# A change to a kernel

A Trainium2 kernel in Tile. Each change is traced through the code before it is run; then its result is given, and at the end why.

## The inputs

From the reference program:

~~~python
D_MODEL = 1024
BATCH = 1
SEQ = 1024
DEPTH = 2
CTX_LEN = 256
GRID_W = 64
N_EVEN = (DEPTH + 1) // 2
N_ODD = DEPTH // 2
NORM_EPS = 1e-6
F32 = jnp.float32
LRU_WIDTH = D_MODEL
LRU_HEADS = 8
LRU_HEAD_DIM = LRU_WIDTH // LRU_HEADS
LRU_CONV = 4
LRU_C = 8.0
S5_WIDTH = D_MODEL // 2
S5_GROUP = 16
S5_GROUPS = S5_WIDTH // S5_GROUP
S5_STATE = 64
S5_DT_MIN = 1e-3
S5_DT_MAX = 1e-1
EVEN_SPLITS = (LRU_WIDTH, 2 * LRU_WIDTH, 2 * LRU_WIDTH + S5_WIDTH)
EVEN_IN = 2 * LRU_WIDTH + 2 * S5_WIDTH
EVEN_MIX = LRU_WIDTH + S5_WIDTH
MLA_HEADS = 8
MLA_Q_RANK = 384
MLA_KV_RANK = 256
MLA_NOPE = 128
MLA_ROPE = 64
MLA_V = 128
MLA_WIDTH = MLA_HEADS * MLA_V
MLA_SPLITS = (MLA_Q_RANK, MLA_Q_RANK + MLA_KV_RANK, MLA_Q_RANK + MLA_KV_RANK + MLA_ROPE)
MLA_IN = MLA_Q_RANK + MLA_KV_RANK + MLA_ROPE + MLA_WIDTH
MLA_SCALE = 1.0 / math.sqrt(MLA_NOPE + MLA_ROPE)
ROPE_AXIS = MLA_ROPE // 2
ROPE_BASE = 10000.0
Q_BLOCK = 128
kernel_name = 'hybrid_rglru_s5_mla_prefix_dit'
~~~

The reference program's inputs, by name, type and shape:

~~~text
x: float32 [1, 1024, 1024]
c: float32 [1, 1024]
ctx: float32 [1, 256, 1024]
c_ctx: float32 [1024]
norm_g: float32 [2, 1024]
mod_w: float32 [2, 1024, 3072]
mod_b: float32 [2, 3072]
ev_w_in: float32 [1, 1024, 3072]
lru_conv_w: float32 [1, 4, 1024]
lru_conv_b: float32 [1, 1024]
lru_wr: float32 [1, 2, 8, 128, 128]
lru_br: float32 [1, 2, 1024]
lru_wi: float32 [1, 2, 8, 128, 128]
lru_bi: float32 [1, 2, 1024]
lru_lam: float32 [1, 2, 1024]
s5_lam_re: float32 [1, 2, 32, 64]
s5_lam_im: float32 [1, 2, 32, 64]
s5_log_dt: float32 [1, 2, 32, 64]
s5_b_re: float32 [1, 2, 32, 64, 16]
s5_b_im: float32 [1, 2, 32, 64, 16]
s5_c_re: float32 [1, 2, 32, 16, 64]
s5_c_im: float32 [1, 2, 32, 16, 64]
s5_d: float32 [1, 32, 16]
s5_glu_w: float32 [1, 512, 512]
s5_glu_b: float32 [1, 512]
ev_w_out: float32 [1, 1536, 1024]
mla_w_in: float32 [1, 1024, 1728]
mla_q_norm: float32 [1, 384]
mla_w_uq: float32 [1, 384, 1536]
mla_kv_norm: float32 [1, 256]
mla_w_ukv: float32 [1, 256, 2048]
mla_w_out: float32 [1, 1024, 1024]
final_g: float32 [1024]
~~~

## The kernel

This version passes the check below. Parts that the changes do not touch are left out, as marked.

~~~python
import math
from contextlib import ExitStack
import numpy as np
import concourse.bass as bass
import concourse.tile as tile
from concourse import mybir
F32 = mybir.dt.float32
F32R = mybir.dt.float32r
AF = mybir.ActivationFunctionType
ALU = mybir.AluOpType
PSUM = bass.MemoryType.PSUM
DRAM = bass.MemoryType.DRAM
NCTX, NLAT, NT = 256, 1024, 1280
BLK = ((0, 256), (256, 512), (768, 512))
SEG = ((0, 256, 1), (256, 1024, 0))
CH, NCH = 8, 160
EXT = NCH + 32
# ... lines 18 to 24 left out
EPS = 1e-6
SCALE = 1.0 / math.sqrt(192.0)
def shape_constants():
    ident = np.eye(128, dtype=np.float32)
# ... lines 29 to 35 left out
    kpow = np.stack([ang, mag], 1).astype(np.float32)
    c = np.arange(NCH)[None, :]
    tau = np.where(d == 0, c, np.where(c < 32, 31 - c, 191 - c)).astype(np.float32)
    e = np.arange(EXT)[None, :]
    mask = np.where(d == 0, e != 0, e != EXT - 1).astype(np.float32)
    dmask = np.zeros((4, 2, 16, 16), np.float32)
    dmask[:, 0] = np.eye(16)
    inv = np.float32(10000.0) ** (-np.arange(0, 32, 2, dtype=np.float32) / np.float32(32))
    t = np.arange(NLAT)
    row = (t // 64).astype(np.float32)[:, None] * inv
    col = (t % 64).astype(np.float32)[:, None] * inv
    cosr, sinr = [], []
    for a in (row, col):
        cosr += [np.cos(a).T, np.cos(a).T]
        sinr += [-np.sin(a).T, np.sin(a).T]
# ... lines 51 to 57 stand in the diff
def lay_out(x, c, ctx, c_ctx, norm_g, mod_w, mod_b, ev_w_in, lru_conv_w, lru_conv_b, lru_wr, lru_br,
            lru_wi, lru_bi, lru_lam, s5_lam_re, s5_lam_im, s5_log_dt, s5_b_re, s5_b_im, s5_c_re, s5_c_im,
            s5_d, s5_glu_w, s5_glu_b, ev_w_out, mla_w_in, mla_q_norm, mla_w_uq, mla_kv_norm, mla_w_ukv,
            mla_w_out, final_g):
    def chan(a):
        return a.reshape(*a.shape[:-1], -1, 128)
    def wtiles(w, n=128):
        k, m = w.shape
# ... lines 66 to 77 left out
    out["w_in"] = wtiles(ev_w_in[0])
# ... lines 79 to 104 left out
class Kernel:
    def __init__(self, ctx, tc, t):
        self.tc, self.nc, self.t = tc, tc.nc, t
# ... lines 108 to 116 stand in the diff
    def big(self, shape=(128, NT), dtype=F32, name="b"):
        self.n += 1
        return self.slots.tile(list(shape), dtype, name=f"{name}_{self.n}", tag="big", bufs=self.nslots)
# ... lines 120 to 127 stand in the diff
        hi = pool.tile(shape, F32R, name=f"{tag}_hi_{self.n}", tag=tag + "h", bufs=bufs)
        nc.scalar.copy(hi, raw)
        lo = pool.tile(shape, F32R, name=f"{tag}_lo_{self.n}", tag=tag + "l", bufs=bufs)
        nc.vector.tensor_sub(lo, raw, hi.bitcast(F32))
        return hi, lo
    def weights(self, src, k, n=128):
        nc = self.nc
        self.n += 1
        raw = self.wp.tile([128, k, n], F32, name=f"wraw_{self.n}", tag="wraw", bufs=2)
        nc.sync.dma_start(raw, src)
        return self.split(raw, self.wp, "w", 2, [128, k, n])
    def mm3(self, out, w, x, start, stop):
        mm = self.nc.tensor.matmul
        mm(out, w[0], x[0], start=start, stop=False)
        mm(out, w[0], x[1], start=False, stop=False)
        mm(out, w[1], x[0], start=False, stop=stop)
    def load_const(self):
        nc, t = self.nc, self.t
        def ld(name):
            a = self.const.tile(list(t[name].shape), F32, name=f"c_{name}", tag=f"c_{name}")
# ... lines 148 to 156 stand in the diff
        self.ones = c.tile([128, 128], F32, name="ones")
        nc.vector.memset(self.ones, 1.0)
        self.eps = c.tile([128, 1], F32, name="eps")
        nc.vector.memset(self.eps, EPS)
        self.half_pi = c.tile([128, 1], F32, name="half_pi")
        nc.vector.memset(self.half_pi, math.pi / 2)
# ... lines 163 to 198 stand in the diff
        LR, LI, LD = self.s5p[:, 0], self.s5p[:, 1], self.s5p[:, 2]
        sm = sp.tile([128, 12, 32], F32, name="s5small")
        dt, lr, th, n_, u, den, nr, fr, fi, x1, x2 = (sm[:, i] for i in range(11))
        self.s5_rho = c.tile([128, 32], F32, name="s5rho")
        self.s5_u8 = c.tile([128, 32], F32, name="s5u8")
        nc.scalar.activation(dt, LD, AF.Exp)
        tt(lr, LR, dt, ALU.mult)
        tt(th, LI, dt, ALU.mult)
        ts(n_, th, INV_2PI, MAGIC, ALU.mult, ALU.add)
        ts(n_, n_, -MAGIC, None, ALU.add)
        stt(u, n_, -C1, th, ALU.mult, ALU.add)
        stt(u, n_, -C2, u, ALU.mult, ALU.add)
# ... lines 211 to 220 stand in the diff
        nc.vector.tensor_copy(self.s5_u8, v[:, :, 18])
        sn = sp.tile([128, 32, NP], F32, name="s5sin")
        hs = sp.tile([128, 32, NP], F32, name="s5half")
        nc.scalar.activation(sn, v, AF.Sin, scale=TWO_PI)
        nc.scalar.activation(hs, v, AF.Sin, scale=ONE_PI)
        tt(hs, hs, hs, ALU.mult)
        ts(hs, hs, -2.0, 1.0, ALU.mult, ALU.add)
        tt(w, bc(lr, NP), kk(1), ALU.mult)
        nc.scalar.activation(w, w, AF.Exp)
# ... lines 230 to 253 left out
        tmp = sp.tile([128, 2, 32, 16], F32, name="s5tmp", tag="pad", bufs=2)
# ... lines 255 to 272 left out
        p4 = lambda a: a.unsqueeze(3).to_broadcast([128, 8, a.shape[2], 16])
        for ch in range(4):
            g0 = 8 * ch
            gs = slice(g0, g0 + 8)
            for k in range(2):
                V = self.big([128, 8, 8, 16], name="s5V")
                x = self.big([128, 8, 8, 16], name="s5x")
                pr, pi = p4(Pre[:, gs, 0:8]), p4(Pim[:, gs, 0:8])
                tt(V, pr, b4(bb[:, k, gs], 8), ALU.mult)
# ... lines 282 to 288 stand in the diff
                    nc.scalar.copy(st, pt)
                    b0 = (g0 + 4 * q) // 2
                    nc.gpsimd.dma_start(scr[b0:b0 + 2, :, k].rearrange("b p g n -> p b g n"),
                                        st.rearrange("p (b g) n -> p b g n", b=2))
            Cs = []
            for k in range(2):
                C = self.big([128, 8, 9, 16], name="s5C")
                x = self.big([128, 8, 9, 16], name="s5x")
                pr, pi = p4(Pre[:, gs, 8:17]), p4(Pim[:, gs, 8:17])
                tt(C, pr, b4(ccp[:, k, gs], 9), ALU.mult)
                tt(x, pi, b4(ccp[:, 1 - k, gs], 9), ALU.mult)
                if k == 0:
                    tt(C, C, x, ALU.subtract)
                else:
                    stt(C, C, -1.0, x, ALU.mult, ALU.subtract)
                for b in range(4):
                    nc.gpsimd.dma_start(scr[g0 // 2 + b, :, 2 + k],
# ... lines 306 to 312 stand in the diff
                    for k in range(2):
                        C = Cs[k][:, 4 * q + g4].rearrange("p m h -> p (m h)")
                        nc.tensor.matmul(o[:, 16:144], pads[k][:, g], C[:, 16:144], start=(k == 0), stop=(k == 1))
# ... lines 316 to 319 left out
                nc.scalar.copy(Kt[:, Q], pk)
                stt(Kt[:, Q, 0:16], self.dmask, self.s5d[:, Q:Q + 1], Kt[:, Q, 0:16], ALU.mult, ALU.add)
        dst = scr[:, :, 4].rearrange("(q b) p g n -> p q b g n", b=2)
        for j in range(8):
            for g4 in range(4):
                d = dst[16 * j:16 * j + 16, :, g4 // 2, g4 % 2]
                nc.gpsimd.dma_start(d[:, :, 16 * j:128], Kt[32 * g4:32 * g4 + 16, :, 0:(8 - j) * 16])
                if j:
# ... lines 328 to 380 stand in the diff
        nc.scalar.activation(e, e, AF.Exp, scale=-1.0)
        ts(s, e, 2.0, None, ALU.add)
        nc.vector.reciprocal(s, s)
        tt(s, s, e, ALU.mult)
        tt(s2, s, s, ALU.mult)
        ts(q, s2, 1.0 / 17, 1.0 / 15, ALU.mult, ALU.add)
        for k in (13, 11, 9, 7, 5, 3, 1):
            tt(q, q, s2, ALU.mult)
            ts(q, q, 1.0 / k, None, ALU.add)
# ... lines 390 to 392 left out
        self.lru_s = self.const.tile([128, 2, 8, 2], F32, name="lrus")
        ts(self.lru_s[:, 0], q, -8.0, None, ALU.mult)
        ts(self.lru_s[:, 1], q, 4.0, None, ALU.mult)
    def head_in(self, h):
        nc = self.nc
        x = self.big([128, NT], name="xa")
        u = self.big([128, NT], name="u")
        cw = lambda k: self.lru[:, h, k:k + 1]
# ... lines 401 to 429 stand in the diff
                for s, z in BLK:
                    p = self.bank([128, z], "g", 3)
                    self.mm3(p, (gw[0][:, q], gw[1][:, q]), tuple(a[:, s:s + z] for a in us), True, True)
                    k = 7 + 2 * d + q
                    nc.scalar.activation(o[:, s:s + z], p, AF.Sigmoid, bias=self.lru[:, h, k:k + 1])
            ri.append((r, i))
        ab = []
        for d in range(2):
            r, i = ri[d]
            a = self.big([128, NT], name="a")
            nc.scalar.activation(a, r, AF.Exp, scale=self.lru_s[:, 0, h, d:d + 1])
            nc.scalar.activation(r, r, AF.Tanh, scale=self.lru_s[:, 1, h, d:d + 1])
            ab.append(a)
        for d in range(2):
            nc.scalar.activation(ri[d][0], ri[d][0], AF.Sqrt)
        hs = []
        for d in range(2):
            (r, i), a = ri[d], ab[d]
            nc.vector.tensor_mul(i, i, u)
            stt(i, a, 1.0, i, ALU.add, ALU.mult)
            nc.vector.tensor_mul(i, i, r)
            if d == 0:
                scan(r, a, i, 0.0, ALU.mult, ALU.add)
            else:
                rv = lambda v, s, z: v[:, s:s + z][:, ::-1]
# ... lines 455 to 462 stand in the diff
        tt, ts, scan = nc.vector.tensor_tensor, nc.vector.tensor_scalar, nc.vector.tensor_tensor_scan
        def tl(shape, tag, bufs=1):
            return sp.tile(shape, F32, name=f"{tag}_{b}", tag=tag, bufs=bufs)
        w = tl([128, 5, 2, 128], "s5wt", 2)
        nc.sync.dma_start(w, self.s5scr[b])
        U = tl([128, 2, NCH], "U", 2)
        for g in range(2):
            c0 = (2 * b + g) * 16
# ... lines 471 to 482 left out
        nc.scalar.activation(cos, cos, AF.Sin, scale=-TWO_PI, bias=self.half_pi)
        rho = tl([128, 2, 2, EXT], "rho")
        for g in range(2):
            nc.scalar.activation(rho[:, :, g], self.mask.unsqueeze(1).to_broadcast([128, 2, EXT]), AF.Copy,
                                 scale=self.s5_rho[:, 2 * b + g:2 * b + g + 1])
# ... lines 488 to 512 left out
        tt(R, R, t2, ALU.add)
        p = self.bank([128, 2, NCH], "s5", 2)
# ... lines 515 to 518 left out
        y = tl([128, 2, NCH], "y")
        nc.scalar.copy(y, p)
# ... lines 521 to 549 stand in the diff
                p = self.bank([128, z], "g", 3)
                for kt in range(4):
                    self.mm3(p, (w[0][:, kt], w[1][:, kt]), (ys[kt][1][:, s:s + z], ys[kt][2][:, s:s + z]), kt == 0, kt == 3)
# ... lines 553 to 560 stand in the diff
        nc.scalar.copy(hi, m)
        lo = alloc([128, width], F32R, name="lo")
        nc.vector.tensor_sub(lo, m, hi.bitcast(F32))
# ... lines 564 to 615 stand in the diff
            nc.sync.dma_start(xr, self.t["xT"][dt])
            for (s, z), i in zip(BLK, (1, 0, 0)):
                p = self.bank([128, z], "mm", 3)
# ... lines 619 to 625 stand in the diff
            else:
# ... lines 627 to 639 stand in the diff
        for dt in range(8):
            al = self.big if dt < 3 else self.far
            hi = al([128, NT + 2], F32R, name="n1hi")
            lo = al([128, NT + 2], F32R, name="n1lo")
# ... lines 644 to 655 stand in the diff
    def proj1(self, nt, lat):
        nc = self.nc
        w = self.weights(self.t["mla_in"][nt], 8)
        n = NLAT if lat else NT
        o = self.big([128, n], name="pr")
        bias = self.wp.tile([128, 2], F32, name=f"bias{nt}", tag="bias", bufs=4)
        off = NCTX if lat else 0
        if lat:
            blocks = [(256 + 342 * i, 342) for i in range(3)]
        else:
            blocks = [(0, 258), (258, 512), (770, 512)]
        for s, z in blocks:
# ... lines 668 to 670 left out
            if s <= 256 < s + z:
                nc.vector.tensor_copy(bias, p[:, 256 - s:258 - s])
            for a, b in ((s, min(s + z, 256)), (max(s, 258), s + z)):
                if a < b:
                    t0 = a - (2 if a >= 258 else 0)
                    nc.vector.tensor_mul(o[:, t0 - off:t0 - off + b - a], p[:, a - s:b - s], self.rstd1[:, t0:t0 + b - a])
        return o, bias
    def low_rank(self, nts, lat, g0):
# ... lines 679 to 701 stand in the diff
        nc = self.nc
        sw = self.big([128, NLAT], name="sw")
        nc.vector.stream_shuffle(sw, src[:, s:s + NLAT], [(i + 16) % 32 for i in range(32)])
        nc.vector.tensor_mul(sw, sw, self.rope_t[1])
        nc.vector.tensor_mul(dst[:, s:s + NLAT], src[:, s:s + NLAT], self.rope_t[0])
        nc.vector.tensor_add(dst[:, s:s + NLAT], dst[:, s:s + NLAT], sw)
    def layer1(self):
        nc, tc = self.nc, self.tc
        self.norm1()
        self.rope_t = []
        for i in range(2):
            r = self.big([128, NLAT], name="rope")
            nc.sync.dma_start(r, self.t["rope"][:, i])
            self.rope_t.append(r)
        self.gdr = self.dram.tile([8, 128, NLAT], F32, name="gdr")
        kr, bias = self.proj1(0, False)
        for s, z, i in ((0, NCTX, 0), (NCTX, NLAT, 1)):
            nc.vector.tensor_scalar(kr[:, s:s + z], kr[:, s:s + z], bias[:, i:i + 1], None, ALU.add)
        self.rope(kr, kr, NCTX)
        self.kr = self.split_big(kr)
        self.ckv = self.low_rank((1, 2), False, 27)
        self.cq = self.low_rank((3, 4, 5), True, 24)
        for h in range(8):
            g, bias = self.proj1(6 + h, True)
            nc.scalar.activation(g, g, AF.Silu, bias=bias[:, 1:2])
            nc.gpsimd.dma_start(self.gdr[h], g)
        self.queries()
    def make_q(self, nt):
        w = self.weights(self.t["w_uq"][nt], 3)
        for s in (0, 512):
            p = self.bank([128, 512], "mm", 3)
            for kt in range(3):
                self.mm3(p, (w[0][:, kt], w[1][:, kt]), tuple(a[:, s:s + 512] for a in self.cq[kt]), kt == 0, kt == 2)
            yield slice(s, s + 512), p
    def queries(self):
        nc = self.nc
        self.qdr = self.dram.tile([8, 128, 2, NLAT], F32R, name="qdr")
        self.qrdr = self.dram.tile([8, 128, NLAT], F32R, name="qrdr")
        for pr in range(4):
            q = self.big([128, NLAT], name="qr")
            for e, p in self.make_q(8 + pr):
                nc.scalar.copy(q[:, e], p)
            self.rope(q, q, 0)
            hi, lo = self.split_big(q, NLAT)
            for r in range(2):
                d = self.qrdr[2 * pr + r]
                own, other = slice(64 * r, 64 * r + 64), slice(64 - 64 * r, 128 - 64 * r)
                nc.gpsimd.dma_start(d[own], hi[own])
                nc.gpsimd.dma_start(d[other], lo[own])
# ... lines 751 to 757 left out
    def load_q(self, h):
# ... lines 759 to 765 left out
        sg = self.big([128, NLAT], name="sgl")
# ... lines 767 to 792 left out
    def attention(self):
        nc = self.nc
        self.rslots.release()
        self.at = self.pool("at", "right")
        self.odr = self.dram.tile([8, 128, NLAT], F32, name="odr")
        units = [(h, p) for h in range(8) for p in range(NLAT // 256)]
        st = {}
        mm = nc.tensor.matmul
        def products(u, e, d, s, z):
            h, p_ = u
            k, q, qr, _, _ = st[h]
            hb = 64 * (h % 2)
            c0 = 256 * p_ + 128 * e
# ... lines 806 to 811 left out
        class Rows:
# ... lines 813 to 816 left out
            def lat(r, n):
# ... lines 818 to 861 left out
        def finish(u, pv):
            h, p_ = u
            _, _, _, sg, o = st[h]
            cs = slice(256 * p_, 256 * p_ + 256)
# ... lines 866 to 868 left out
        with self.tc.manual_schedule():
# ... lines 870 to 878 left out
            kk, fs = self.make_k(0)
# ... lines 880 to 882 left out
            prev = None
            for n in range(len(units) + 1):
                u = units[n] if n < len(units) else None
                if u and u[0] < 7:
                    h, nxt = u[0] + 1, u[0] // 2 + 1
                    if u[1] == 0:
                        nq = self.load_q(h)
                        nk, fs = self.make_k(h)
# ... lines 891 to 958 left out
                if u:
                    prev = (u, (r0, r1), late_)
        self.at.release()
    def out1(self):
        nc = self.nc
        self.rslots = self.pool("D", "right")
        os = []
        for h in range(8):
            o = self.big([128, NLAT], name="o")
# ... lines 968 to 997 stand in the diff
def program(tc, t, upto=None):
# ... lines 999 to 1005 stand in the diff
    import concourse.bacc as bacc
    from concourse.bass_utils import run_bass_kernel_spmd
    arrays = lay_out(**{k: np.asarray(v) for k, v in inputs.items()})
    nc = bacc.Bacc("TRN2", target_bir_lowering=False, num_devices=1)
    t = {k: nc.dram_tensor(f"in_{k}", a.shape, F32, kind="ExternalInput").ap() for k, a in arrays.items()}
    t["out"] = nc.dram_tensor("out_xT", (8, 128, NLAT), F32, kind="ExternalOutput").ap()
# ... lines 1012 to 1015 left out
~~~

## The check

Each version is built for the chip and then run in the instruction-level simulator with its race detector on. The run must end, and the outputs must be finite and agree with the reference within bounds. A version can fail by a data race, a semaphore race, a deadlock, NaN or inf, wrong values, a read of memory that it has not written, or a refusal by the build. The simulator fills memory that was never written with NaN and refuses most reads of bytes that still belong to an earlier tile. Tile gives a tile its slot at its first write; tiles of one tag take their slots in the order in which the code first writes them, while other ready work may be reordered; a deadlock over slots is found when the kernel is built.

## Change 1, to the kernel above

~~~diff
--- before.py
+++ after.py
@@ -51,7 +51,7 @@
     cosr, sinr = np.concatenate(cosr, 0), np.concatenate(sinr, 0)
     rope = np.stack([np.concatenate([cosr, cosr], 0), np.concatenate([sinr, sinr], 0)], 1)
     return {
-        "ident": ident, "kpow": kpow, "tau": tau, "mask": mask,
+        "ident": ident, "sel": np.tile(np.eye(32, 2, dtype=np.float32), (4, 1)), "kpow": kpow, "tau": tau, "mask": mask,
         "dmask": dmask.reshape(128, 16), "rope": rope.astype(np.float32),
     }
 ROPE_ORDER = np.concatenate([np.arange(0, 16), np.arange(32, 48), np.arange(16, 32), np.arange(48, 64)])
@@ -108,9 +108,8 @@
         self.const = ctx.enter_context(tc.tile_pool(name="const", bufs=1))
         self.dram = ctx.enter_context(tc.tile_pool(name="dram", bufs=1, space=DRAM))
         self.n = 0
-    def pool(self, name, side="left", space=None):
-        kw = {"space": space} if space else {"side": side}
-        return self.tc.alloc_tile_pool(name=name, bufs=1, **kw)
+    def pool(self, name, side="left"):
+        return self.tc.alloc_tile_pool(name=name, bufs=1, side=side, reuse_waits="tile")
     def tl(self, pool, shape, tag, bufs, dtype=F32):
         self.n += 1
         return pool.tile(shape, dtype, name=f"{tag}_{self.n}", tag=tag, bufs=bufs)
@@ -120,8 +119,16 @@
     def far(self, shape=(128, NT), dtype=F32, name="f"):
         self.n += 1
         return self.rslots.tile(list(shape), dtype, name=f"{name}_{self.n}", tag="far", bufs=16)
+    def bslot(self, shape=(128, NT), dtype=F32, name="s"):
+        self.n += 1
+        return self.bp.tile(list(shape), dtype, name=f"{name}_{self.n}", tag="b", bufs=7)
     def bank(self, shape, tag, bufs):
-        return self.tl(self.ps, shape, tag, bufs)
+        n = math.prod(shape[1:])
+        p = self.tl(self.ps, [128, 512], tag, bufs)[:, 0:n]
+        if len(shape) == 2:
+            return p
+        names = "abc"[:len(shape) - 1]
+        return p.rearrange(f"p ({' '.join(names)}) -> p {' '.join(names)}", **dict(zip(names, shape[1:])))
     def split(self, raw, pool, tag, bufs, shape):
         nc = self.nc
         self.n += 1
@@ -148,9 +155,9 @@
             nc.sync.dma_start(a, t[name])
             return a
         self.cT = ld("cT")
-        self.mod_b, self.gains = ld("mod_b"), ld("gains")
         self.s5p = ld("s5p")
-        self.kpow, self.tau, self.mask = ld("kpow"), ld("tau"), ld("mask")
+        self.tau, self.mask = ld("tau"), ld("mask")
+        self.sel, self.mod_b, self.gains = ld("sel"), ld("mod_b"), ld("gains")
         self.ident = ld("ident")
         self.lru, self.dmask, self.s5d = ld("lru"), ld("dmask"), ld("s5d")
         c = self.const
@@ -163,36 +170,67 @@
         self.cs = c.tile([128, 8, 32], F32, name="cs")
         nc.vector.memset(self.cs, 0.0)
         nc.scalar.activation(self.cs[:, :, 0:2], self.cT, AF.Silu)
-    def modulate(self, parts, out):
+        self.gneg = c.tile([128, 29], F32, name="gneg")
+        nc.vector.tensor_scalar(self.gneg, self.gains[:, 0:29], -1.0, None, ALU.mult)
+        self.mod = {}
+        for layer, part in ((0, 0), (0, 1), (0, 2), (1, 0), (1, 1), (1, 2)):
+            self.mod[layer, part] = c.tile([128, 2, 8], F32, name=f"mod{layer}{part}")
+    def mod_load(self, runs, alloc):
         nc, t = self.nc, self.t
-        pm = self.bank([128, 512], "s5", 2)
+        tiles = []
+        for j in range(4):
+            m = alloc([128, 2, 512], name="mw")
+            c0 = 0
+            for layer, part, k0, nk in runs:
+                a = part * 1024 + 128 * k0
+                nc.sync.dma_start(m[:, :, c0:c0 + 128 * nk],
+                                  t["mod_w"][layer, 256 * j:256 * j + 256, a:a + 128 * nk].rearrange("(a p) c -> p a c", a=2))
+                c0 += 128 * nk
+            tiles.append(m)
+        return tiles
+    def mod_unit(self, runs, tiles, alloc, tag="s5", bufs=2):
+        nc = self.nc
+        pm = self.bank([128, 512], tag, bufs)
         for kt in range(8):
-            for q, (layer, part) in enumerate(parts):
-                mw = self.big([128, 1024], name="mw")
-                nc.sync.dma_start(mw, t["mod_w"][layer, kt * 128:(kt + 1) * 128, part * 1024:(part + 1) * 1024])
-                for s in range(2):
-                    b = 2 * q + s
-                    nc.tensor.matmul(pm[32 * b:32 * b + 32, :], self.cs[:, kt, :], mw[:, s * 512:(s + 1) * 512],
-                                     start=(kt == 0), stop=(kt == 7))
-        row = self.big([128, 512], name="mrow")
+            g = 32 * (kt % 4)
+            nc.tensor.matmul(pm[g:g + 32, :], self.cs[:, kt, :], tiles[kt // 2][:, kt % 2], start=(kt < 4), stop=(kt >= 4))
+        row = alloc([128, 512], name="mrow")
         nc.vector.tensor_copy(row, pm)
-        pt = self.bank([128, 4, 4, 32], "s5", 2)
+        pt = self.bank([128, 4, 2], tag, bufs)
         for cc in range(4):
-            nc.tensor.transpose(pt[:, cc].rearrange("p b i -> p (b i)"), row[:, cc * 128:(cc + 1) * 128], self.ident)
-        for q, (layer, part) in enumerate(parts):
-            bias = self.mod_b[:, layer, part].rearrange("p (b cc) -> p cc b", b=2)
+            nc.tensor.matmul(pt[:, cc], row[:, 128 * cc:128 * cc + 128], self.sel, start=True, stop=True)
+        c0 = 0
+        for layer, part, k0, nk in runs:
             for i in range(2):
-                nc.vector.tensor_add(out[q][:, i].rearrange("p (b cc) -> p cc b", b=2),
-                                     pt[:, :, 2 * q:2 * q + 2, i], bias)
-    def norm_scale(self, mod_sc, layer):
-        g = self.gains[:, 8 * layer:8 * layer + 8]
+                nc.vector.tensor_add(self.mod[layer, part][:, i, k0:k0 + nk], pt[:, c0:c0 + nk, i],
+                                     self.mod_b[:, layer, part, k0:k0 + nk])
+            c0 += nk
+    def norm_scale(self, layer, k0, nk):
+        sc = self.mod[layer, 1]
+        g = self.gneg[:, 8 * layer + k0:8 * layer + k0 + nk]
         for i in range(2):
-            self.nc.vector.scalar_tensor_tensor(mod_sc[:, i], mod_sc[:, i], 1.0, g, ALU.add, ALU.mult)
-    def rstd_from(self, banks, out, n, off=0):
-        nc = self.nc
+            self.nc.vector.scalar_tensor_tensor(sc[:, i, k0:k0 + nk], sc[:, i, k0:k0 + nk], 1.0, g, ALU.add, ALU.mult)
+    def neg_rstd(self, banks, tmp, n):
+        nc = self.nc
+        r, t, u = tmp
         for ps, s, z in banks:
-            nc.scalar.activation(out[:, s:s + z], ps[:, 0:z], AF.Sqrt, bias=self.eps, scale=1.0 / n)
-        nc.vector.reciprocal(out, out)
+            e = slice(s, s + z)
+            nc.scalar.activation(r[:, e], ps, AF.Ln, bias=self.eps, scale=1.0 / n)
+        for ps, s, z in banks:
+            e = slice(s, s + z)
+            nc.scalar.activation(r[:, e], r[:, e], AF.Exp, scale=-0.5)
+            nc.scalar.activation(t[:, e], r[:, e], AF.Square, scale=math.sqrt(0.5 / n))
+            nc.vector.scalar_tensor_tensor(u[:, e], ps, n * EPS, t[:, e], ALU.add, ALU.mult)
+            nc.vector.scalar_tensor_tensor(u[:, e], u[:, e], -1.5, r[:, e], ALU.add, ALU.mult)
+        return u
+    def column_sums(self, acc, n=NT, tag="g", bufs=3):
+        blocks = BLK if n == NT else [(s, min(512, n - s)) for s in range(0, n, 512)]
+        banks = []
+        for s, z in blocks:
+            p = self.bank([128, z], tag, bufs)
+            self.nc.tensor.matmul(p, self.ones, acc[:, s:s + z], start=True, stop=True)
+            banks.append((p, s, z))
+        return banks
     def s5_setup(self):
         nc, t, c, sp = self.nc, self.t, self.const, self.sp
         tt, ts, stt = nc.vector.tensor_tensor, nc.vector.tensor_scalar, nc.vector.scalar_tensor_tensor
@@ -211,10 +249,12 @@
         stt(u, n_, -C3, u, ALU.mult, ALU.add)
         ts(u, u, INV_2PI, None, ALU.mult)
         NP = 19
-        v = sp.tile([128, 32, NP], F32, name="s5v")
-        w = sp.tile([128, 32, NP], F32, name="s5w")
+        v = sp.tile([128, 32, NP], F32, name="s5v", tag="st", bufs=2)
+        w = sp.tile([128, 32, NP], F32, name="s5w", tag="st", bufs=2)
         bc = lambda a, k: a.unsqueeze(2).to_broadcast([128, 32, k])
-        kk = lambda i: self.kpow[:, i].unsqueeze(1).to_broadcast([128, 32, NP])
+        kpow = sp.tile([128, 2, NP], F32, name="s5k")
+        nc.sync.dma_start(kpow, t["kpow"])
+        kk = lambda i: kpow[:, i].unsqueeze(1).to_broadcast([128, 32, NP])
         tt(v, bc(u, NP), kk(0), ALU.mult)
         ts(w, v, MAGIC, -MAGIC, ALU.add, ALU.add)
         tt(v, v, w, ALU.subtract)
@@ -282,7 +322,7 @@
                 tt(x, pi, b4(bb[:, 1 - k, gs], 8), ALU.mult)
                 tt(V, V, x, ALU.subtract if k == 0 else ALU.add)
                 for q in range(2):
-                    pt = self.bank([128, 4, 128], "mm", 3)
+                    pt = self.bank([128, 4, 128], "s5", 2)
                     for g in range(4):
                         nc.tensor.transpose(pt[:, g], V[:, 4 * q + g].rearrange("p j h -> p (j h)"), self.ident)
                     st = sp.tile([128, 4, 128], F32, name=f"s5st{ch}{k}{q}", tag="st", bufs=2)
@@ -306,7 +346,7 @@
                                         C[:, 2 * b:2 * b + 2, 1:9].rearrange("p g m h -> p g (m h)"))
                 Cs.append(C)
             for q in range(2):
-                pk = self.bank([128, 144], "g", 3)
+                pk = self.bank([128, 144], "s5", 2)
                 for g4 in range(4):
                     g = g0 + 4 * q + g4
                     o = pk[32 * g4:32 * g4 + 32]
@@ -328,53 +368,78 @@
                     nc.gpsimd.dma_start(d[:, :, 0:16 * j], Kt[32 * g4 + 16:32 * g4 + 32, :, (9 - j) * 16:144])
     def norm0(self):
         nc, t = self.nc, self.t
-        self.sh0 = self.const.tile([128, 2, 8], F32, name="sh0")
-        self.sc0 = self.const.tile([128, 2, 8], F32, name="sc0")
         xt = []
         for kt in range(8):
             x = self.big([128, NT], name="xT")
             nc.sync.dma_start(x, t["xT"][kt])
             xt.append(x)
-        self.modulate(((0, 0), (0, 1)), (self.sh0, self.sc0))
-        self.norm_scale(self.sc0, 0)
-        st = [self.bank([128, z], "g", 3) for _, z in BLK]
-        for kt in range(8):
+        runs = [((0, 0, 2 * u, 2), (0, 1, 2 * u, 2)) for u in range(4)]
+        mw = [self.mod_load(r, self.far) for r in runs]
+        acc = self.big([128, NT], name="acc0")
+        nc.scalar.activation(acc, xt[0], AF.Square)
+        for kt in range(1, 8):
             sq = self.big([128, NT], name="sq")
             nc.scalar.activation(sq, xt[kt], AF.Square)
-            for (s, z), p in zip(BLK, st):
-                nc.tensor.matmul(p, self.ones, sq[:, s:s + z], start=(kt == 0), stop=(kt == 7))
-        rstd = self.big([128, NT], name="rstd0")
-        self.rstd_from([(p, s, z) for (s, z), p in zip(BLK, st)], rstd, 1024)
+            nc.vector.tensor_add(acc, acc, sq)
+        banks = self.column_sums(acc)
+        rstd = self.neg_rstd(banks, [self.big(name="rs0") for _ in range(3)], 1024)
         self.n0 = []
-        for kt in range(8):
-            x = xt[kt]
-            hi = self.far(dtype=F32R, name="n0hi")
-            lo = self.far(dtype=F32R, name="n0lo")
-            for s, z, i in SEG:
-                e = slice(s, s + z)
-                nc.vector.scalar_tensor_tensor(x[:, e], x[:, e], self.sc0[:, i, kt:kt + 1], rstd[:, e], ALU.mult, ALU.mult)
-                sh = self.sh0[:, i, kt:kt + 1]
-                nc.scalar.activation(hi[:, e], x[:, e], AF.Identity, bias=sh)
-                nc.vector.scalar_tensor_tensor(lo[:, e], x[:, e], sh, hi.bitcast(F32)[:, e], ALU.add, ALU.subtract)
-            self.n0.append((hi, lo))
-    def w_in(self, nt, evac, tag="mm"):
-        w = self.weights(self.t["w_in"][nt], 8)
-        for s, z in BLK:
-            p = self.bank([128, z], tag, 3)
+        sh, sc = self.mod[0, 0], self.mod[0, 1]
+        for u in range(4):
+            self.mod_unit(runs[u], mw[u], self.row)
+            self.norm_scale(0, 2 * u, 2)
+            for kt in (2 * u, 2 * u + 1):
+                x = xt[kt]
+                hi = self.far(dtype=F32R, name="n0hi")
+                lo = self.far(dtype=F32R, name="n0lo")
+                for s, z, i in SEG:
+                    e = slice(s, s + z)
+                    nc.vector.scalar_tensor_tensor(x[:, e], x[:, e], sc[:, i, kt:kt + 1], rstd[:, e], ALU.mult, ALU.mult)
+                    b = sh[:, i, kt:kt + 1]
+                    nc.scalar.activation(hi[:, e], x[:, e], AF.Identity, bias=b)
+                    nc.vector.scalar_tensor_tensor(lo[:, e], x[:, e], b, hi.bitcast(F32)[:, e], ALU.add, ALU.subtract)
+                self.n0.append((hi, lo))
+    def row(self, shape, name):
+        return self.tl(self.const, shape, name, 1)
+    def w_in(self, nts, evacs):
+        ws = [self.weights(self.t["w_in"][nt], 8) for nt in nts]
+        ps = [[self.bank([128, z], tag, 3) for _, z in BLK] for tag, _ in zip(("mm", "g"), nts)]
+        def part(w, p, b, kt):
+            s, z = BLK[b]
+            self.mm3(p[b], (w[0][:, kt], w[1][:, kt]), tuple(a[:, s:s + z] for a in self.n0[kt]), kt == 0, kt == 7)
+        if len(nts) == 1:
+            for b in range(3):
+                for kt in range(8):
+                    part(ws[0], ps[0], b, kt)
+        else:
             for kt in range(8):
-                self.mm3(p, (w[0][:, kt], w[1][:, kt]), tuple(a[:, s:s + z] for a in self.n0[kt]), kt == 0, kt == 7)
-            evac(p, s, z)
-    def ub(self, i):
-        nc = self.nc
-        u = self.big([128, CH, NCH], name="uT")
-        def evac(p, s, z):
-            nc.scalar.copy(u[:, :, s // CH:(s + z) // CH], p.rearrange("p (c j) -> p j c", j=CH))
-        self.w_in(16 + i, evac, "mm" if i % 2 == 0 else "g")
-        nc.gpsimd.dma_start(self.udr[128 * i:128 * i + 128], u)
+                for w, p in zip(ws, ps):
+                    for b in range(3):
+                        part(w, p, b, kt)
+        for evac, p in zip(evacs, ps):
+            for b, (s, z) in enumerate(BLK):
+                evac(p[b], s, z)
+    def raw_in(self, nts, outs, chunked):
+        nc = self.nc
+        evacs, tiles = [], []
+        for _ in nts:
+            if chunked:
+                o = self.big([128, CH, NCH], name="raw")
+                def evac(p, s, z, o=o):
+                    nc.scalar.copy(o[:, :, s // CH:(s + z) // CH], p.rearrange("p (c j) -> p j c", j=CH))
+            else:
+                o = self.big([128, NT], name="raw")
+                def evac(p, s, z, o=o):
+                    nc.scalar.copy(o[:, s:s + z], p)
+            evacs.append(evac)
+            tiles.append(o)
+        self.w_in(nts, evacs)
+        for o, d in zip(tiles, outs):
+            nc.gpsimd.dma_start(d, o)
     def lru_prep(self):
         nc = self.nc
         lam = self.lru[:, :, 5:7]
-        sp = self.const.tile([128, 4, 8, 2], F32, name="lrusp")
+        sp = self.big([128, 4, 8, 2], name="lrusp")
         e, s, s2, q = (sp[:, i] for i in range(4))
         tt, ts, stt = nc.vector.tensor_tensor, nc.vector.tensor_scalar, nc.vector.scalar_tensor_tensor
         nc.scalar.activation(e, lam, AF.Abs)
@@ -401,29 +466,21 @@
         def evac(p, s, z):
             nc.scalar.copy(x[:, s:s + z], p)
             nc.scalar.activation(u[:, s:s + z], p, AF.Identity, bias=cw(4), scale=cw(2))
-        self.w_in(h, evac)
+        self.w_in((h,), (evac,))
         stt = nc.vector.scalar_tensor_tensor
         for s, z, _ in SEG:
             for k, d in ((0, -2), (1, -1), (3, 1)):
                 a, b = s + max(0, -d), s + z - max(0, d)
                 stt(u[:, a:b], x[:, a + d:b + d], cw(k), u[:, a:b], ALU.mult, ALU.add)
-        uh = self.big([128, NT], F32R, name="uh")
-        nc.scalar.copy(uh, u)
-        ul = self.big([128, NT], F32R, name="ul")
-        nc.vector.tensor_sub(ul, u, uh.bitcast(F32))
-        sg = self.big([128, NT], name="sg")
-        def evac_g(p, s, z):
-            nc.scalar.activation(sg[:, s:s + z], p, AF.Silu)
-        self.w_in(8 + h, evac_g)
-        return u, (uh, ul), sg
-    def head_mix(self, h, u, us, sg):
+        return u, self.split_big(u)
+    def head_mix(self, h, u, us):
         nc = self.nc
         stt, scan = nc.vector.scalar_tensor_tensor, nc.vector.tensor_tensor_scan
         ri = []
         for d in range(2):
-            raw = self.tl(self.sp, [128, 2, 128], "gwraw", 3)
+            raw = self.tl(self.gp, [128, 2, 128], "gwraw", 2)
             nc.sync.dma_start(raw, self.t["gate_w"][h, :, 2 * d:2 * d + 2])
-            gw = self.split(raw, self.sp, "gw", 3, [128, 2, 128])
+            gw = self.split(raw, self.gp, "gw", 2, [128, 2, 128])
             r = self.big([128, NT], name="r")
             i = self.big([128, NT], name="i")
             for q, o in ((0, r), (1, i)):
@@ -455,8 +512,7 @@
                 scan(rv(r, 0, NCTX), rv(a, 0, NCTX), rv(i, 0, NCTX), 0.0, ALU.mult, ALU.add)
                 scan(rv(r, NCTX, NLAT), rv(a, NCTX, NLAT), rv(i, NCTX, NLAT), r[:, 0:1], ALU.mult, ALU.add)
             hs.append(r)
-        nc.vector.tensor_add(hs[0], hs[0], hs[1])
-        nc.vector.tensor_mul(hs[0], hs[0], sg)
+        nc.gpsimd.tensor_add(hs[0], hs[0], hs[1])
         nc.gpsimd.dma_start(self.mixdr[h], hs[0])
     def s5_batch(self, b):
         nc, sp = self.nc, self.sp
@@ -521,29 +577,18 @@
         for g in range(2):
             c0 = (2 * b + g) * 16
             nc.gpsimd.dma_start(self.ydr[c0:c0 + 16].rearrange("h j c -> j h c"), y[:, g])
-    def s5_gate(self):
-        nc = self.nc
-        sgb = []
-        for i in range(4):
-            s_ = self.big([128, CH, NCH], name="sgb")
-            def evac(p, s, z, s_=s_):
-                nc.scalar.activation(s_[:, :, s // CH:(s + z) // CH], p.rearrange("p (c j) -> p j c", j=CH), AF.Silu)
-            self.w_in(20 + i, evac)
-            sgb.append(s_)
-        return sgb
-    def s5_out(self, sgb):
+    def s5_out(self):
         nc = self.nc
         ys = []
         for i in range(4):
-            y = self.big([128, NT], name="yg")
+            y = self.far([128, NT], name="yg")
             nc.sync.dma_start(y, self.ydr[128 * i:128 * i + 128].rearrange("p j c -> p (j c)"))
             nc.scalar.activation(y, y, AF.Gelu_apprx_tanh)
-            yh = self.big([128, NT], F32R, name="yh")
-            nc.scalar.copy(yh, y)
-            yl = self.big([128, NT], F32R, name="yl")
-            nc.vector.tensor_sub(yl, y, yh.bitcast(F32))
-            ys.append((y, yh, yl))
+            ys.append((y, *self.split_big(y, alloc=self.far)))
         for i in range(4):
+            gb = self.big([128, CH, NCH], name="gb")
+            nc.sync.dma_start(gb, self.gbdr[128 * i:128 * i + 128])
+            nc.scalar.activation(gb, gb, AF.Silu)
             w = self.weights(self.t["glu_w"][i], 4)
             g = self.big([128, NT], name="glu")
             for s, z in BLK:
@@ -553,8 +598,16 @@
                 nc.scalar.activation(g[:, s:s + z], p, AF.Sigmoid, bias=self.gains[:, 29 + i:30 + i])
             nc.vector.tensor_mul(g, g, ys[i][0])
             m = self.big([128, NT], name="mixb")
-            nc.vector.tensor_mul(m.rearrange("p (c j) -> p j c", j=CH), g.rearrange("p (j c) -> p j c", j=CH), sgb[i])
-            self.mix[8 + i] = self.split_big(m)
+            nc.vector.tensor_mul(m.rearrange("p (c j) -> p j c", j=CH), g.rearrange("p (j c) -> p j c", j=CH), gb)
+            self.mix[8 + i] = self.split_big(m, alloc=self.bslot if i < 3 else self.big)
+    def mix_a(self, h):
+        nc = self.nc
+        m, g = self.big(name="mixa"), self.big(name="ga")
+        nc.sync.dma_start(m, self.mixdr[h])
+        nc.sync.dma_start(g, self.gadr[h])
+        nc.scalar.activation(g, g, AF.Silu)
+        nc.vector.tensor_mul(m, m, g)
+        self.mix[h] = self.split_big(m, alloc=self.big if h in (2, 3) else self.far)
     def split_big(self, m, width=NT, alloc=None):
         nc, alloc = self.nc, alloc or self.big
         hi = alloc([128, width], F32R, name="hi")
@@ -564,52 +617,55 @@
         return hi, lo
     def layer0(self):
         nc, tc = self.nc, self.tc
-        self.udr = self.dram.tile([512, CH, NCH], F32, name="udr")
-        self.ydr = self.dram.tile([512, CH, NCH], F32, name="ydr")
-        self.mixdr = self.dram.tile([8, 128, NT], F32, name="mixdr")
-        self.x1dr = self.dram.tile([8, 128, NT], F32, name="x1dr")
+        dr = lambda name, shape: self.dram.tile(shape, F32, name=name)
+        self.udr, self.ydr, self.gbdr = (dr(n, [512, CH, NCH]) for n in ("udr", "ydr", "gbdr"))
+        self.mixdr, self.gadr, self.x1dr = (dr(n, [8, 128, NT]) for n in ("mixdr", "gadr", "x1dr"))
         self.slots, self.nslots = self.pool("L"), 11
         self.wp = self.pool("wp", "right")
         self.rslots = self.pool("n0", "right")
         self.norm0()
+        self.gp = self.pool("gw")
+        self.sp = self.pool("setup")
+        urows = lambda d, i: d[128 * i:128 * i + 128]
+        self.raw_in((16, 17), [urows(self.udr, i) for i in (0, 1)], True)
         self.lru_prep()
-        self.sp = self.pool("setup")
+        heads = {0: self.head_in(0)}
         self.s5_setup()
+        self.raw_in((18, 19), [urows(self.udr, i) for i in (2, 3)], True)
         self.sp.release()
         self.sp = self.pool("sp")
-        for i in range(4):
-            self.ub(i)
-        prev = None
         for h in range(8):
-            cur = self.head_in(h)
-            if prev is not None:
-                self.head_mix(h - 1, *prev)
+            if h < 7:
+                heads[h + 1] = self.head_in(h + 1)
+            self.head_mix(h, *heads.pop(h))
             self.s5_batch(2 * h)
             self.s5_batch(2 * h + 1)
-            prev = cur
-        self.head_mix(7, *prev)
+            if h == 0:
+                gate = [((0, 2, 4 * u, 4),) for u in range(2)]
+                for r in gate:
+                    self.mod_unit(r, self.mod_load(r, self.big), self.row)
+        for i in range(4):
+            self.raw_in((20 + i,), [urows(self.gbdr, i)], True)
+        for h in range(8):
+            self.raw_in((8 + h,), [self.gadr[h]], False)
         self.sp.release()
+        self.gp.release()
+        self.bp = self.pool("B")
+        self.mix = [None] * 12
+        self.s5_out()
+        for h in range(8):
+            self.mix_a(h)
+        self.out0()
+        self.bp.release()
         self.slots.release()
-        self.slots, self.nslots = self.pool("B"), 19
-        self.mix = [None] * 12
-        sgb = self.s5_gate()
-        self.rslots.release()
-        self.rslots = self.pool("C", "right")
-        self.s5_out(sgb)
-        for h in range(8):
-            m = self.big(name="mixa")
-            nc.sync.dma_start(m, self.mixdr[h])
-            self.mix[h] = self.split_big(m, alloc=self.far)
-        k = self.const
-        self.gt0, self.sh1, self.sc1, self.gt1 = (k.tile([128, 2, 8], F32, name=n) for n in ("gt0", "sh1", "sc1", "gt1"))
-        self.modulate(((0, 2), (1, 0)), (self.gt0, self.sh1))
-        self.modulate(((1, 1), (1, 2)), (self.sc1, self.gt1))
-        self.norm_scale(self.sc1, 1)
-        self.out0()
+        self.slots, self.nslots = self.pool("B1"), 19
+        self.rstd1 = self.neg_rstd(self.sums1, [self.big(name="rs1") for _ in range(3)], 1024)
     def out0(self):
         nc = self.nc
         order = [8, 9, 10, 11, 0, 1, 2, 3, 4, 5, 6, 7]
-        acc = self.big([128, NT], name="acc1")
+        runs = [((1, part, 4 * u, 4),) for part in (1, 0, 2) for u in range(2)]
+        gt = self.mod[0, 2]
+        acc = self.bslot([128, NT], name="acc1")
         for dt in range(8):
             ws = [self.weights(self.t["w_out"][dt, :, 6 * i:6 * i + 6], 6) for i in range(2)]
             xr = self.big([128, NT], name="xr")
@@ -619,7 +675,7 @@
                 for n, kt in enumerate(order):
                     w = ws[kt // 6]
                     self.mm3(p, (w[0][:, kt % 6], w[1][:, kt % 6]), tuple(a[:, s:s + z] for a in self.mix[kt]), n == 0, n == 11)
-                nc.vector.scalar_tensor_tensor(xr[:, s:s + z], p, self.gt0[:, i, dt:dt + 1], xr[:, s:s + z], ALU.mult, ALU.add)
+                nc.vector.scalar_tensor_tensor(xr[:, s:s + z], p, gt[:, i, dt:dt + 1], xr[:, s:s + z], ALU.mult, ALU.add)
             nc.gpsimd.dma_start(self.x1dr[dt], xr)
             if dt == 0:
                 nc.scalar.activation(acc, xr, AF.Square)
@@ -627,13 +683,10 @@
                 sq = self.big([128, NT], name="sq1")
                 nc.scalar.activation(sq, xr, AF.Square)
                 nc.vector.tensor_add(acc, acc, sq)
-        self.rstd1 = self.big([128, NT], name="rstd1")
-        banks = []
-        for s, z in BLK:
-            p = self.bank([128, z], "g", 3)
-            nc.tensor.matmul(p, self.ones, acc[:, s:s + z], start=True, stop=True)
-            banks.append((p, s, z))
-        self.rstd_from(banks, self.rstd1, 1024)
+            if dt < 6:
+                self.mod_unit(runs[dt], self.mod_load(runs[dt], self.far), self.row)
+        self.norm_scale(1, 0, 8)
+        self.sums1 = self.column_sums(acc)
     def norm1(self):
         nc = self.nc
         self.n1 = []
@@ -644,12 +697,12 @@
             x = self.big([128, NT + 2], name="n1x")
             nc.sync.dma_start(x[:, 0:256], self.x1dr[dt, :, 0:256])
             nc.sync.dma_start(x[:, 258:], self.x1dr[dt, :, 256:])
-            nc.vector.tensor_copy(x[:, 256:258], self.sh1[:, ::-1, dt])
+            nc.vector.tensor_copy(x[:, 256:258], self.mod[1, 0][:, ::-1, dt])
             nc.scalar.copy(hi[:, 256:258], x[:, 256:258])
             nc.vector.tensor_sub(lo[:, 256:258], x[:, 256:258], hi.bitcast(F32)[:, 256:258])
             for s, z, i in ((0, 256, 1), (258, NLAT, 0)):
                 e = slice(s, s + z)
-                sc = self.sc1[:, i, dt:dt + 1]
+                sc = self.mod[1, 1][:, i, dt:dt + 1]
                 nc.scalar.activation(hi[:, e], x[:, e], AF.Copy, scale=sc)
                 nc.vector.scalar_tensor_tensor(lo[:, e], x[:, e], sc, hi.bitcast(F32)[:, e], ALU.mult, ALU.subtract)
             self.n1.append((hi, lo))
@@ -679,23 +732,23 @@
         nc = self.nc
         n = NLAT if lat else NT
         segs = ((0, NLAT, 1),) if lat else ((0, NCTX, 0), (NCTX, NLAT, 1))
-        blocks = ((0, 512), (512, 512)) if lat else BLK
         os = []
-        banks = [self.bank([128, z], "g", 3) for _, z in blocks]
         for m, nt in enumerate(nts):
             o, bias = self.proj1(nt, lat)
-            sq = self.big([128, n], name="sq")
             for s, z, i in segs:
                 nc.vector.tensor_scalar(o[:, s:s + z], o[:, s:s + z], bias[:, i:i + 1], None, ALU.add)
-            nc.scalar.activation(sq, o, AF.Square)
-            for (s, z), p in zip(blocks, banks):
-                nc.tensor.matmul(p, self.ones, sq[:, s:s + z], start=(m == 0), stop=(m == len(nts) - 1))
             os.append(o)
-        r = self.big([128, n], name="rq")
-        self.rstd_from([(p, s, z) for (s, z), p in zip(blocks, banks)], r, 128 * len(nts))
+            if m == 0:
+                acc = self.big([128, n], name="acc")
+                nc.scalar.activation(acc, o, AF.Square)
+            else:
+                sq = self.big([128, n], name="sq")
+                nc.scalar.activation(sq, o, AF.Square)
+                nc.vector.tensor_add(acc, acc, sq)
+        r = self.neg_rstd(self.column_sums(acc, n), [self.big([128, n], name="rq") for _ in range(3)], 128 * len(nts))
         res = []
         for m, o in enumerate(os):
-            nc.vector.scalar_tensor_tensor(o, o, self.gains[:, g0 + m:g0 + m + 1], r, ALU.mult, ALU.mult)
+            nc.vector.scalar_tensor_tensor(o, o, self.gneg[:, g0 + m:g0 + m + 1], r, ALU.mult, ALU.mult)
             res.append(self.split_big(o, n, self.far if lat else self.big))
         return res
     def rope(self, dst, src, s):
@@ -968,30 +1021,31 @@
             nc.sync.dma_start(o, self.odr[h])
             os.append(self.split_big(o, NLAT, self.far))
         xs = []
-        st = [self.bank([128, 512], "g", 3) for _ in range(2)]
+        accs = [self.big([128, 512], name="acc2") for _ in range(2)]
         for dt in range(8):
             w = self.weights(self.t["w_o"][dt], 8)
             x = self.big([128, NLAT], name="x1")
             nc.sync.dma_start(x, self.x1dr[dt, :, NCTX:])
-            sq = self.big([128, NLAT], name="sq2")
             for b in range(2):
-                s = 512 * b
+                e = slice(512 * b, 512 * b + 512)
                 p = self.bank([128, 512], "mm", 3)
                 for kt in range(8):
-                    self.mm3(p, (w[0][:, kt], w[1][:, kt]), tuple(a[:, s:s + 512] for a in os[kt]), kt == 0, kt == 7)
-                nc.vector.scalar_tensor_tensor(x[:, s:s + 512], p, self.gt1[:, 0, dt:dt + 1], x[:, s:s + 512], ALU.mult, ALU.add)
-                nc.scalar.activation(sq[:, s:s + 512], x[:, s:s + 512], AF.Square)
-                nc.tensor.matmul(st[b], self.ones, sq[:, s:s + 512], start=(dt == 0), stop=(dt == 7))
+                    self.mm3(p, (w[0][:, kt], w[1][:, kt]), tuple(a[:, e] for a in os[kt]), kt == 0, kt == 7)
+                nc.vector.scalar_tensor_tensor(x[:, e], p, self.mod[1, 2][:, 0, dt:dt + 1], x[:, e], ALU.mult, ALU.add)
+                if dt == 0:
+                    nc.scalar.activation(accs[b], x[:, e], AF.Square)
+                else:
+                    sq = self.big([128, 512], name="sq2")
+                    nc.scalar.activation(sq, x[:, e], AF.Square)
+                    nc.vector.tensor_add(accs[b], accs[b], sq)
             xs.append(x)
-        r = self.big([128, NLAT], name="rf")
         for b in range(2):
-            s = 512 * b
-            nc.scalar.activation(r[:, s:s + 512], st[b], AF.Sqrt, bias=self.eps, scale=1.0 / 1024)
-            nc.vector.reciprocal(r[:, s:s + 512], r[:, s:s + 512])
+            r = self.neg_rstd(self.column_sums(accs[b], 512), [self.big([128, 512], name="rf") for _ in range(3)], 1024)
+            e = slice(512 * b, 512 * b + 512)
             for dt in range(8):
                 x = xs[dt]
-                nc.vector.scalar_tensor_tensor(x[:, s:s + 512], x[:, s:s + 512], self.gains[:, 16 + dt:17 + dt], r[:, s:s + 512], ALU.mult, ALU.mult)
-                nc.sync.dma_start(self.t["out"][dt, :, s:s + 512], x[:, s:s + 512])
+                nc.vector.scalar_tensor_tensor(x[:, e], x[:, e], self.gneg[:, 16 + dt:17 + dt], r, ALU.mult, ALU.mult)
+                nc.sync.dma_start(self.t["out"][dt, :, e], x[:, e])
         self.slots.release()
         self.rslots.release()
         self.wp.release()
@@ -999,7 +1053,7 @@
     with ExitStack() as ctx:
         k = Kernel(ctx, tc, t)
         for phase in ((k.load_const, k.layer0, k.layer1), (k.attention,), (k.out1,)):
-            with tc.tile_pool(name="ps", bufs=1, space=PSUM) as k.ps:
+            with tc.tile_pool(name="ps", bufs=1, space=PSUM, reuse_waits="tile") as k.ps:
                 for step in phase:
                     step()
 def kernel(**inputs):
~~~

### Trace

**1. Hunks in order.**
- Constants: new `sel` [128,2]; `kpow` leaves the const pool.
- `pool` and the PSUM pool gain `reuse_waits="tile"`. `bslot` adds tag "b" with 7 slots. `bank` always takes a [128,512] tile.
- `load_const`: `gneg` [128,29] and six `mod` tiles. `mod_load`, `mod_unit` and `row` replace `modulate`.
- `neg_rstd` replaces `rstd_from`; `column_sums` is new.
- s5 setup: `v` and `w` move to tag "st"; `pt` and `pk` move to the "s5" banks.
- `norm0`, `w_in`, `raw_in`, `head_in`, `head_mix` are reworked. The gates go through DRAM (`gadr`, `gbdr`).
- `layer0`: pools L, gw, setup/sp, B, then B1 with 19 big slots; n0 stays open.
- `out0` gets the layer 1 modulation. `low_rank` and `out1` use an accumulator and `neg_rstd`.

**2. Is `mod_unit` arithmetically right?** Tile j holds rows 256j + 128a + p, so `tiles[kt // 2][:, kt % 2]` is K-tile kt. Quadrant 32·(kt%4) receives kt with `start=(kt < 4)` and kt+4 with `stop`. The Trainium skill's PSUM page says that a first matmul clears the bits of its bank only on the quadrants it writes, so the four groups stay apart. `sel` has a one at partitions 32b+i, column i, so `row.T @ sel` sums the four quadrants. `pt[:, cc]` is chunk cc, and the runs cover 4 chunks (2+2, or 4). Each `pt` matmul stands alone, so clearing the bank loses nothing. The values agree.

**3. Signs in `neg_rstd`.** r = (v+eps)^-0.5; t = 0.5r²/n; u = (ps + n·EPS)·t = 0.5r²(v+eps); then (u − 1.5)·r is minus the Newton step. `gneg` is minus the gain, with columns 0:29 covering both norms, final, q and kv. In `norm_scale` the negative factor meets negative `rstd`, and `proj1` multiplies by `rstd1` with the scale already in n1. The shift columns 256:258 take `mod[1, 0]` unscaled and are read raw into `bias`. Signs cancel everywhere printed. Each `scalar_tensor_tensor` has at most one PSUM tensor, which VectorE allows.

**4. Slots in `norm0`.** Big: xt 8, acc 1, sq rotating over 2, hence 11. `rs0` needs 3: the two sq slots and the acc slot, which `column_sums` frees before Ln has its banks. Far: 16 mw tiles; n0 pairs for kt 0 and 1 take the four tiles that unit 0 has finished with, and the last pair takes unit 3's. Fits.

**5. Slots in the head loop (11).** Live in `head_mix(h)`: head h+1's u, hi, lo (3), head h's u, hi, lo (3), r and i for both d (4): 10. The two `a` tiles come after the gate matmuls free hi and lo: 3+1+4+2 = 10. At h = 0 the mod tiles need 4 beside head 1's 3. Closed by the count.

**6. `s5_out`, `mix_a`, `out0`.** Tag "b": six mix tiles plus `acc1`, exactly 7. Far: 12 for ys, later 12 for mix_a (h other than 2, 3), plus 4 mod tiles: 16. Big: i = 3 gives 2, h = 2, 3 give 4, so 6 held, and xr and sq rotate over 5. `sums1` holds three "g" banks across the pool change, and they are read before any other "g" use. `mod[1, 1]` is complete before `norm_scale(1, 0, 8)`, since dt 0 and 1 produce it.

**7. Space in layer 1.** The big and far tags size to n1's 1282 floats, 5128 B, padded to 5152: 19·5152 + 16·5152 = 180320. wp: six 4096 B tiles plus bias 128 = 24704. The const tiles that are printed or inferable (mrow 2048, cs 1024, mask 768, tau 640, ident and ones 512 each, mod 384, and the rest) come to about 7.8 KB. The sum is near 212.8 KB against about 208 KiB. Tight, but it does not exceed the limit on the printed shapes; setup and attention pools cannot be totalled, as parts are left out.

**8. Big slots in layer 1 (19).** `norm1` prints `al = self.big if dt < 3 else self.far`, so n1 holds 6 big tiles, read by `proj1` until the last gate h = 7. `rstd1` is 1 (r and t of `rs1` free early). `rope_t` is 2, read again in `queries()`. `self.kr = self.split_big(kr)` is 2, stored on the object and not read again before `low_rank`. So 11 are held.

kv call, two nts: o 2, acc 1, sq 1 gives 15. Then acc frees and `rq` takes 3: 16. Then the hi/lo pairs go to big: `self.far if lat else self.big`, 4 tiles kept as `ckv`. Held after it: 15.

**9. q call, three nts, `lat` True.** Does the accumulator fit?
- m = 0: o makes 16, acc makes 17.
- m = 1: o makes 18, sq makes 19; sq frees after the add.
- m = 2: o takes 19. `sq = self.big([128, n], name="sq")` needs a twentieth.

What could free a slot? acc waits for the add that reads this sq. The three o tiles wait for the final scale, which needs r, which needs acc. n1 and `rstd1` wait for `proj1(6 + h, True)`, whose `g` is a later tile of the same tag. `rope_t` waits for `queries`, whose tiles are later still. `kr` and `ckv` have their readers after this call, in lines left out; nothing printed before this point reads them to their end.

The old code kept the sum of squares in PSUM: 15 + 3 o + 1 sq = 19, and r took the freed sq slot. That matches the constant 19 exactly and confirms the count.

**10. Would it go on past that sq?** `neg_rstd` asks for three `rq` tiles with three o still live: 15 + 3 + 3 = 21. A second shortage stands behind the first.

**11. Remaining places.** `out1`: xs 8, two acc2, sq2, then rf 3; at most about 14, below 19. `column_sums` there uses "g" one bank at a time.

**12. Weighing.** Modulation, signs, PSUM groups and layer 0 slots close. The q call of `low_rank` needs 20 and then 21 slots of 19, on every schedule because first writes of one tag keep code order. The slot wait is circular and should be found at build time. The close space total is the lesser risk.

Verdict before the run: it deadlocks (chance of passing: 5 in 100).

### Result

The version deadlocked.

~~~text
DeadlockException: Deadlock detected!
Tile sq_814_7057 (needed by I-7058, InstActivation from kernel.py::746) is waiting for a slot of tag 'big' of pool 'B1' (bufs=19); all of that tag's slots are held by acc_800_6876, hi_768_6567, hi_790_6779, hi_792_6784, lo_769_6569, lo_791_6781, lo_793_6786, n1hi_735_6372, n1hi_738_6384, n1hi_741_6396, n1lo_736_6373, n1lo_739_6385, n1lo_742_6397, pr_796_6794, pr_803_6884, pr_810_6975, rope_759_6468, rope_760_6470, rs1_734_6356.
Tile mm_835_7189 (needed by I-7190, InstMatmult from kernel.py::148) is waiting for a slot of tag 'mm' of pool 'ps' (bufs=3); all of that tag's slots are held by mm_829_7100, mm_830_7127, mm_831_7153.
Tile w_hi_845_7361 (needed by I-7362, InstTensorCopy from kernel.py::136) is waiting for a slot of tag 'wh' of pool 'wp' (bufs=2); all of that tag's slots are held by w_hi_833_7183, w_hi_839_7272.
Tile wraw_856_7537 (needed by I-7538, InstDMACopy from kernel.py::144) is waiting for a slot of tag 'wraw' of pool 'wp' (bufs=2); all of that tag's slots are held by wraw_844_7359, wraw_850_7448.
If the tiles on a line above must be live at the same time, raise bufs= for their tag or give some of them another tag.
  line 1066, in kernel: with tile.TileContext(nc) as tc:
~~~

## Trying a fix

Step 9 found this: `sq_814` is the twentieth `big` tile, and the 19 holders named are its 15 plus `pr_796`, `pr_803`, `pr_810` and `acc_800`. Step 10's `rq` shortage needs mending too. `n1` holds 10 of 16 `far` slots, so six stand free for these temporaries.

~~~diff
--- before.py
+++ after.py
@@ -734,4 +734,5 @@
         segs = ((0, NLAT, 1),) if lat else ((0, NCTX, 0), (NCTX, NLAT, 1))
         os = []
+        tmp = self.far if lat else self.big
         for m, nt in enumerate(nts):
             o, bias = self.proj1(nt, lat)
@@ -740,11 +741,11 @@
             os.append(o)
             if m == 0:
-                acc = self.big([128, n], name="acc")
+                acc = tmp([128, n], name="acc")
                 nc.scalar.activation(acc, o, AF.Square)
             else:
-                sq = self.big([128, n], name="sq")
+                sq = tmp([128, n], name="sq")
                 nc.scalar.activation(sq, o, AF.Square)
                 nc.vector.tensor_add(acc, acc, sq)
-        r = self.neg_rstd(self.column_sums(acc, n), [self.big([128, n], name="rq") for _ in range(3)], 128 * len(nts))
+        r = self.neg_rstd(self.column_sums(acc, n), [tmp([128, n], name="rq") for _ in range(3)], 128 * len(nts))
         res = []
         for m, o in enumerate(os):
~~~

The q call now peaks at 18 of 19 `big` slots. In `far`, 10 plus `acc` and `sq` or three `rq` gives at most 13. The last `lo` waits for the final `rq`, whose last reader, the in-place scale for m = 2, needs no slot. Tile sizes stay the same. A fault in the left-out attention or setup lines, or a race that the deadlock hid, is the remaining risk. Chance of passing: 83 in 100.

The patched version passed the check.

The run confirms that the build no longer deadlocks and that outputs, races and space pass the check; the patched version was not run on a chip. It cures the fault for the check and keeps the accumulator and `neg_rstd`. In the q call the last `lo` takes the slot of the last `rq` in `far`, but its own data already puts it after the scale for m = 2, which is the last reader of that `rq`, so the slot wait adds no order. Moving `rq` was not tested apart from moving `acc` and `sq`.

## Why change 1 failed

A slot frees only after its tile's last access, because Tile's release of a tile depends on all of its accessors; that first writes of one tag keep code order is the check's stated rule. So a tile asked for while every slot of its tag waits on it, or on later tiles of that tag, can never be placed. Before the change the PSUM accumulation kept the sum out of `big`. The waits on `mm`, `wh` and `wraw` are likely knock-on waits.

On a chip. The build stops while the instructions are being ordered, so no program exists and nothing reaches a chip.

The trace in hindsight. The verdict was right, and step 9 decided it, with the right tag, call and tile. Step 10's second shortage is arithmetic from the code that the message does not reach; no run tested it alone, and the patched version takes the three `rq` tiles of that call from `far` as well. Step 9's claim that `kr` and `ckv` live on rested partly on left-out lines, and the message settles it by listing their tiles. Step 7's constant total was partly inferred; the patched version keeps those pools and tile sizes and builds, which settles the space doubt.

To carry over. When a change puts more tiles into a tag, as when an accumulator moves there from PSUM, recount that tag at the call with the most live tiles, including tables that are held only for a later reader and any extra temporaries of the new normalisation.
